# A change to a kernel

A Trainium2 kernel in Tile for eight cores. Each change is traced through the code before it is run; then its result is given, and at the end why.

## The inputs

From the reference program:

~~~python
D_MODEL = 1024
BATCH = 1
SEQ = 512
DEPTH = 1
PLE_DIM = 256
ATTN_WIDTH = D_MODEL // 2
CONV_WIDTH = D_MODEL - ATTN_WIDTH
ATTN_HEAD_DIM = 64
N_ATTN_HEADS = ATTN_WIDTH // (2 * ATTN_HEAD_DIM)
ATTN_V_DIM = 2 * ATTN_HEAD_DIM
QK_COLS = N_ATTN_HEADS * 2 * ATTN_HEAD_DIM
V_COLS = N_ATTN_HEADS * ATTN_V_DIM
IN_COLS = 2 * QK_COLS + V_COLS + 2 * CONV_WIDTH
CONV_KERNEL = 31
ROPE_THETA = 10000.0
Q_BLOCK = 128
N_PEER_HEADS = 8
N_KEYS = 128
N_EXPERTS = N_KEYS * N_KEYS
PEER_TOPK = 16
PEER_QUERY_DIM = 256
PEER_HALF = PEER_QUERY_DIM // 2
PEER_CHUNK = 128
EPS = 1e-6
kernel_name = "hymba_conv_diffattn_peer_ple"
_drawn_inputs = setup_float32
def setup_float32(seed: int = 0) -> dict:
    key = jax.random.key(0)
    ks = jax.random.split(key, 24)
    f32 = jnp.float32
    nrm = lambda k, shape, s: jax.random.normal(k, shape, f32) * s
    gain = lambda k, shape: 1.0 + 0.02 * jax.random.normal(k, shape, f32)
    L, D = DEPTH, D_MODEL
    return {
        "x": nrm(ks[0], (BATCH, SEQ, D), 1.0),
        "p": nrm(ks[1], (DEPTH, BATCH, SEQ, PLE_DIM), 1.0),
        "attn_norm_g": gain(ks[2], (L, D)),
        "w_in": nrm(ks[3], (L, D, IN_COLS), D ** -0.5),
        "lambda_q1": nrm(ks[4], (L, ATTN_HEAD_DIM), 0.1),
        "lambda_k1": nrm(ks[5], (L, ATTN_HEAD_DIM), 0.1),
        "lambda_q2": nrm(ks[6], (L, ATTN_HEAD_DIM), 0.1),
        "lambda_k2": nrm(ks[7], (L, ATTN_HEAD_DIM), 0.1),
        "subln_g": gain(ks[8], (L, ATTN_V_DIM)),
        "conv_w": nrm(ks[9], (L, CONV_KERNEL, CONV_WIDTH), CONV_KERNEL ** -0.5),
        "conv_b": nrm(ks[10], (L, CONV_WIDTH), 0.02),
        "conv_ln_g": gain(ks[11], (L, CONV_WIDTH)),
        "conv_ln_b": nrm(ks[12], (L, CONV_WIDTH), 0.02),
        "w_out": nrm(ks[13], (L, D, D), D ** -0.5),
        "ffn_norm_g": gain(ks[14], (L, D)),
        "peer_wq": nrm(ks[15], (L, D, N_PEER_HEADS * PEER_QUERY_DIM), D ** -0.5),
        "peer_keys": nrm(ks[16], (L, 2, N_KEYS, PEER_HALF), PEER_HALF ** -0.5),
        "peer_u": nrm(ks[17], (L, N_EXPERTS, D), D ** -0.5),
        "peer_v": nrm(ks[18], (L, N_EXPERTS, D), N_PEER_HEADS ** -0.5),
        "ple_norm_g": gain(ks[19], (L, D)),
        "ple_w_gate": nrm(ks[20], (L, D, D), D ** -0.5),
        "ple_w_proj": nrm(ks[21], (L, PLE_DIM, D), PLE_DIM ** -0.5),
        "final_norm_g": gain(ks[22], (D,)),
    }
def setup_float32(seed=0):
    import zlib
    import numpy as np
    out = dict(_drawn_inputs(seed))
    spreads = {}
    factors = {'subln_g': 8.811,
     'conv_ln_g': 10.033,
     'conv_ln_b': 19.228,
     'ffn_norm_g': 7.935,
     'ple_norm_g': 200.0,
     'final_norm_g': 22.378}
    for name, (base, spread) in spreads.items():
        noise = np.random.default_rng([zlib.crc32(name.encode()), seed]).standard_normal(out[name].shape)
        drawn = base * np.exp(spread * noise) if base else spread * noise
        out[name] = __import__('jax').numpy.asarray(drawn.astype(out[name].dtype))
    for name, factor in factors.items():
        out[name] = (out[name] * factor).astype(out[name].dtype)
    return out
def setup_inputs():
    return {k: jnp.asarray(v).astype(jnp.bfloat16) for k, v in setup_float32(0).items()}
~~~

## The kernel

This version passes the check below. Parts that the changes do not touch are left out, as marked.

~~~python
import numpy as np
import ml_dtypes
import concourse.bass as bass
from concourse import mybir
AL = mybir.AluOpType
AF = mybir.ActivationFunctionType
BF = mybir.dt.bfloat16
F32 = mybir.dt.float32
F16 = mybir.dt.float16
U32 = mybir.dt.uint32
AX = mybir.AxisListType
RG = [list(range(8))]
# ... lines 13 to 23 left out
def _tables():
# ... lines 25 to 37 left out
    pair = np.zeros((128, 128), np.float32)
    for a in range(128):
        for b in range(128):
            pair[a, b] = 1.0 if a % 32 == b % 32 else 0.0
    cb = np.concatenate([sel.reshape(128, 64), iot, ir, pair], axis=1).astype(bf)
    codes = []
    for i0, ni, nj in CAND:
        for i in range(i0, i0 + ni):
            for j in range(nj):
                codes.append(i * 16 + j)
    cu = np.concatenate([np.arange(128), np.array(codes)]).astype(np.uint32)
    cu = np.tile(cu[None], (128, 1))
    sc = np.zeros((2, 128, 3), np.float32)
    for s in range(2):
        sc[s, :, 0] = s
        sc[s, :, 1] = 1 - s
        sc[s, :, 2] = 0.0 if s else -BIG
    return tab, cb, cu, sc
CAND = [(0, 1, 16), (1, 1, 8), (2, 2, 5), (4, 4, 3), (8, 8, 1)]
NU = 8
NC = sum(a * b for _, a, b in CAND)
def kernel(tc, ins, outs):
    nc = tc.nc
    V, S, P, T, Y = nc.vector, nc.scalar, nc.gpsimd, nc.tensor, nc.sync
# ... lines 62 to 67 left out
    def after(ins_, other):
        tc.add_manual_dep(ins_.ins, other.ins.name,
                          mybir.DependencyInfo(mybir.DependencyClass.Sync, mybir.DependencyReason.DATA),
                          reason="hold a bulk load back")
    queue = []
    def bulk(out, in_, hold=None):
        d = Y.dma_start(out=out, in_=in_)
        if hold is not None:
            after(d, hold)
        elif len(queue) >= 3:
            after(d, queue[-3])
        queue.append(d)
    def exch(dst, src, pattern, gather=False, **sizes):
        with tc.collective(replica_groups=RG, shared_outs=[dst], sems=1) as cc:
            kw = dict(repeat=pattern) if gather else dict(rearrange=pattern)
            inc = cc.remote_dma_broadcast_einops(dst, src, remote_sem=cc.sems[0], sizes=sizes or None, **kw)
            cc.wait_inc(cc.sems[0], inc, acquire=[dst])
    with tc.sbuf_pool(name="const", bufs=1) as cp, \
# ... lines 86 to 92 left out
        def put(shape, dt=BF):
            return ps.tile(list(shape), dt, name="ut", tag="ut", bufs=2)
        def psm(shape, dt=F32, name="sm"):
            return ps.tile(list(shape), dt, name=name, tag="acc", bufs=2)
        UT = bp.tile([128, 8, 2048], BF, name="UT")
        wo = bp.tile([128, 8, 1024], BF, name="wo", tag="wog")
# ... lines 99 to 109 left out
        cu = cp.tile([128, 128 + NC], U32, name="cu")
        ip = cp.tile([128, 256], BF, name="ip")
        ident, perm = ip[:, 0:128], ip[:, 128:256]
        tri = cp.tile([128, 128], BF, name="tri")
# ... lines 114 to 116 left out
        id2 = cp.tile([128, 64], BF, name="id2")
        wz = cp.tile([128, 256], BF, name="wz")
        id16 = cp.tile([128, 128], F16, name="id16")
        pair, identf = cf[:, 0:128], cf[:, 128:256]
        ones = cp.tile([128, 128], F32, name="ones")
        onesb = cp.tile([128, 1], BF, name="onesb")
        epst = cp.tile([128, 4], F32, name="epst")
        mhalf = cp.tile([128, 4], F32, name="mhalf")
# ... lines 125 to 127 left out
        gT = cp.tile([128, 32], F32, name="gT")
        lnT = gT[:, 24:32]
        gB = cp.tile([128, 2, 256], BF, name="gB")
# ... lines 131 to 135 left out
        sc = cp.tile([128, 3], F32, name="sc")
        cbb = cp.tile([128, 1], BF, name="cbb")
        cbf = cp.tile([128, 1], F32, name="cbf")
        V.memset(oneb[:], 1.0)
        V.memset(wz[:].bitcast(U32), 0)
        P.affine_select(out=ident, in_=oneb[:], pattern=[[1, 128]], compare_op=AL.is_equal, fill=0.0, base=0, channel_multiplier=-1)
        P.affine_select(out=tri[:], in_=wz[:, 0:128], pattern=[[-1, 128]], compare_op=AL.is_ge, fill=-BIG, base=0, channel_multiplier=1)
        V.memset(mhalf[:], -0.5)
        V.memset(epst[:], EPS)
        V.memset(vrow2[:].bitcast(U32), 0)
        V.memset(ones[:], 1.0)
        V.memset(onesb[:], 1.0)
        def pw(ms, nm):
            rs = cp.tile(list(ms.shape), F32, name="rs" + nm)
            P.tensor_tensor(rs[:], ms, mhalf[: ms.shape[0], : ms.shape[1]], AL.pow)
            return rs
        def rstd_from(ss, scale, nm):
            ms = cp.tile([ss.shape[0], ss.shape[1]], F32, name="ms" + nm)
            V.tensor_scalar(ms[:], ss, scale, EPS, AL.mult, AL.add)
            return pw(ms[:], nm)
        uv = ins["peer_u"][0].rearrange("(a p) f -> p a f", p=128)
        ur = [None] * 16
        def load_u(a, hold=None):
            ur[a] = bp.tile([128, 1024], BF, name="uv%d" % a, tag="uv", bufs=16)
            bulk(ur[a][:], uv[:, a], hold)
        ucount = [0]
        def ugrp(n, eng, deep=False):
            for _ in range(n):
                a = ucount[0]
                ucount[0] += 1
                pu = pmm("ut2", (128, 8, 128), BF) if deep and a % 2 else put([128, 8, 128])
                for k in range(8):
                    T.transpose(pu[:, k], ur[a][:, k * 128:(k + 1) * 128], ident)
                dst = UT[:, :, a * 128:(a + 1) * 128]
                if eng == "S" or (eng == "B" and a % 2):
# ... lines 171 to 176 stand in the diff
            tab = pa.tile([128, 4, 97], F16, name="tab")
            tabx = pa.tile([128, 4, 257], F16, name="tabx")
            ctr = pa.tile([128, 4, 257], F16, name="ctr")
            mk = pa.tile([128, 512], BF, name="mk")
            U = pa.tile([128, 544], BF, name="U")
            xv = ins["x"][0]
            for b in range(2):
                Y.dma_start(out=xs[:, b], in_=xv[b * 128:b * 128 + 128, :])
            pid = Y.partition_id()
            s_ = pid % 2
            h_ = pid // 2
            for b in range(2, 4):
                Y.dma_start(out=xs[:, b], in_=xv[b * 128:b * 128 + 128, :])
            S.dma_start(out=tab[:], in_=tab_d[:, :, :])
            P.dma_start(out=vrow[0:8], in_=ins["attn_norm_g"][0].rearrange("(k p) -> k p", p=128))
            S.activation(junk0[:], mhalf[:], AF.Square)
            for i in range(2):
                o = 128 + 64 * i
                V.tensor_copy(ip[:, o:o + 32], ip[:, o - 96:o - 64])
                V.tensor_copy(ip[:, o + 32:o + 64], ip[:, o - 128:o - 96])
            V.tensor_copy(id16[:], ident)
# ... lines 198 to 203 stand in the diff
                src = ip if src is None else src
                for i in range(n):
                    T.matmul(warm[:], src[:, 0:128], src[:, 0:256], start=True, stop=True)
            keep_warm(6, wz)
            s_pe = T.partition_id() % 2
            keep_warm(4, wz)
            Y.dma_start(out=vrow2[0:15], in_=ins["conv_w"][0].rearrange("k c -> (k c)")[0:1920].rearrange("(k p) -> k p", p=128))
            Y.dma_start(out=vrow2[15:16, 0:64], in_=ins["conv_w"][0, 30:31, :])
            Y.dma_start(out=vrow2[16:20], in_=ins["conv_ln_g"][0].rearrange("(k p) -> k p", p=128))
            Y.dma_start(out=vrow2[20:24], in_=ins["conv_ln_b"][0].rearrange("(k p) -> k p", p=128))
            wv = ins["w_in"][0].rearrange("(k p) c -> p k c", p=128)
            Y.dma_start(out=W[:, :, 128:256], in_=wv[:, :, bass.ds(h_ * 128 + 512, 128)])
            Y.dma_start(out=W[:, :, 0:128], in_=wv[:, :, bass.ds(h_ * 128, 128)])
            Y.dma_start(out=sc[:], in_=sc_d[bass.ds(s_, 1), :, :].rearrange("o p b -> (o p) b"))
# ... lines 218 to 232 stand in the diff
            rsx = pa.tile([128, 4], F32, name="rsx")
            junk = pa.tile([128, 1024], BF, name="junk")
            junk2 = pa.tile([128, 1024], BF, name="junk2")
            aT = pa.tile([128, 8, 512], BF, name="aT")
            cs = pa.tile([128, 2, 512], F16, name="cs")
            rr = pa.tile([128, 512], F16, name="rr")
# ... lines 239 to 243 left out
            vt = pa.tile([128, 4, 128], BF, name="vt")
            D = pa.tile([128, 16, 64], BF, name="D")
# ... lines 246 to 248 left out
            on = pa.tile([128, 2, 128], BF, name="on")
            ys = pa.tile([128, 256], BF, name="ys")
            kyr = pa.tile([128, 2, 128], BF, name="kyr")
            pes = []
            pts = {}
            korder = (0, 4, 1, 5, 2, 6, 3, 7)
            def transpose_x(b):
                for hk in range(2):
                    if b % 2 == 0:
                        pts[b // 2, hk] = put([128, 4, 256]) if b < 2 else pmm("pt", (128, 4, 256), BF)
# ... lines 259 to 272 stand in the diff
                V.scalar_tensor_tensor(junk2[:], xs[:, b], 1.0 / 1024, xs[:, b], AL.mult, AL.mult, accum_out=ss[:, b:b + 1])
            def sq_half(b):
                S.activation(junk[:, 0:512], xs[:, b, 0:512], AF.Square, scale=0.03125, accum_out=ss[:, b:b + 1])
# ... lines 276 to 283 stand in the diff
                for b in (2 * hb, 2 * hb + 1):
                    V.tensor_scalar(ctr[:, b], tabx[:, b], rsx[:, b:b + 1], None, AL.mult)
            def proj(out, c0, c1, toks, ks_=korder):
                for k in ks_:
                    T.matmul(out, W[:, k, c0:c1], aT[:, k, toks], start=k == 0, stop=k == 7)
            def tables(hb):
                csP = put([128, 2, 256], F32)
                for b in (2 * hb, 2 * hb + 1):
                    t = (b % 2) * 128
                    for dst, lt in ((csP[:, 0, t:t + 128], ctr[:, b, 0:128]), (csP[:, 1, t:t + 128], ctr[:, b, 128:256]),
                                    (rrP[:, b * 128:b * 128 + 128], ctr[:, b, 256:257].to_broadcast([128, 128]))):
                        T.matmul(dst, lt, id16[:], start=True, stop=True)
                S.copy(cs[:, :, hb * 256:hb * 256 + 256], csP[:])
            def rot(tb, src, c0):
                n = src.shape[-1]
                V.tensor_tensor(u1[:, c0:c0 + n], src, tb[:, 0], AL.mult)
                V.tensor_tensor(u2[:, c0:c0 + n], src, tb[:, 1], AL.mult)
            def rope(out, c0):
                n = out.shape[-1]
                T.matmul(out, ident, u1[:, c0:c0 + n], start=True, stop=False)
# ... lines 304 to 349 stand in the diff
            rot(cs[:, :, bass.ds(s_dv * 256, 256)], pq[:], 0)
# ... lines 351 to 362 stand in the diff
            def v_mm(b):
                for k in range(8):
                    T.matmul(pvv[:, b], aT[:, k, b * 128:(b + 1) * 128], W[:, k, 256:384], start=k == 0, stop=k == 7)
            def score_mm(b, c, tile):
                T.matmul(tile[:, 0:384 + 128 * b], qk[c * 64:c * 64 + 64, b * 128:(b + 1) * 128], qk[c * 64:c * 64 + 64, 256:640 + 128 * b], start=True, stop=True)
            def soft(b, c, tile):
# ... lines 369 to 371 left out
                V.tensor_tensor_reduce(sm[:, 0:n], tile[:, 0:n], mk[:, 512 - n:512] if b == 0 else mk[:], -0.125 / 256, 3.0e38, AL.add, AL.min, mx[:, i:i + 1])
                pe = pa.tile([128, 512], BF, name="pe", bufs=4)
                S.activation(pe[:, 0:n], sm[:, 0:n], AF.Exp, bias=mx[:, i:i + 1], scale=-1.0, accum_out=zz[:, i:i + 1])
                pes.append(pe)
            pS = [pmm("pS"), put([128, 512], F32), pmm("pS"), pmm("pS")]
            for i in range(3):
                score_mm(i // 2, i % 2, pS[i])
            v_mm(0)
            soft(0, 0, pS[0])
            V.scalar_tensor_tensor(U[0:64, 30:542], th[:], 1.0, pccn[0:64, :], AL.add, AL.mult)
# ... lines 382 to 417 stand in the diff
                V.tensor_tensor(rz[:, 2 * b + 1:2 * b + 2], rz[:, 2 * b + 1:2 * b + 2], nlam[:], AL.mult)
                dgp = pa.tile([128, 2, 128], BF, name="dgp", bufs=2)
                for c in range(2):
                    V.tensor_scalar(dgp[:, c], ident, rz[:, 2 * b + c:2 * b + c + 1], None, AL.mult)
# ... lines 422 to 427 left out
            so = pa.tile([128, 2], F32, name="so")
            mso = pa.tile([128, 2], F32, name="mso")
            ro = pa.tile([128, 2], F32, name="ro")
            def pv_mm(b, pcT):
                pO = pmm("pO", (128, 128))
# ... lines 433 to 441 stand in the diff
            dg1 = combine(1)
            S.copy(pcT0[:, 0:3], pT0[:, 0:3])
            pT1 = pmm("pT1", (128, 4, 128))
            pcT1 = tr_p(1, dg1, pT1)
            S.copy(pcT1[:], pT1[:])
            yF = pa.tile([128, 4, 2, 32], BF, name="yF")
            V.tensor_copy(yF[0:64], yR[:, 0::2])
            V.tensor_copy(yF[64:128], yR[:, 1::2])
# ... lines 450 to 455 stand in the diff
                    T.matmul(pst[:, w:w + 1], src[:, k], onesb[:], start=k == 0, stop=k == 3)
            oTs = pa.tile([128, 256], BF, name="oTs")
            pTo = ptp([128, 256])
            st = pa.tile([64, 4], F32, name="st")
            V.tensor_scalar(st[:, 0:2], pst[:], 1.0 / 512, None, AL.mult)
            V.scalar_tensor_tensor(st[:, 2:3], st[:, 0:1], st[:, 0:1], st[:, 1:2], AL.mult, AL.subtract)
            rl = rstd_from(st[:, 2:3], -1.0, "ln")
# ... lines 463 to 492 stand in the diff
            oTv = oT[:].rearrange("p (h s) i -> p h (s i)", s=2)
# ... lines 494 to 506 stand in the diff
            sh = pa.tile([128, 2], F32, name="sh")
            hn = pa.tile([128, 2, 256], BF, name="hn")
            rh = []
# ... lines 510 to 525 stand in the diff
                src = pht[c][:].rearrange("p b (q t) -> p q b t", q=4)
                dst = mTs[c][:].rearrange("p q (b t) -> p q b t", b=2)
                if c:
                    S.copy(dst, src)
                else:
                    V.tensor_copy(dst, src)
            with tc.collective(replica_groups=RG, shared_outs=[t[:] for t in mT], sems=4) as cc:
                incs = [cc.remote_dma_broadcast_einops(mT[i][:], mTs[i // 2][:, i % 2 * 2:i % 2 * 2 + 2], remote_sem=cc.sems[i], repeat="R p q t -> S p R q t") for i in range(4)]
                for i in range(4):
                    cc.wait_inc(cc.sems[i], incs[i], acquire=[mT[i][:]])
            pk = ptp([128, 256])
# ... lines 537 to 543 stand in the diff
            po = pb.tile([64, 256], BF, name="po")
            mvq = [mT[i][:].rearrange("p r q (j i) -> p q j r i", j=4) for i in range(4)]
            mvc = [[mvq[2 * c + q // 2][:, q % 2] for q in range(4)] for c in range(2)]
            ks = [(c, q, 2 * q + c) for c in range(2) for q in range(4)]
            qT = pb.tile([128, 2, 512], BF, name="qT", tag="yr", bufs=2)
# ... lines 549 to 556 left out
            for c in range(2):
                for hb in range(2):
                    sl = slice(hb * 256, hb * 256 + 256)
                    if c == 0:
                        S.copy(qT[:, c, sl], pqs[c][:, sl])
                    else:
                        V.tensor_copy(qT[:, c, sl], pqs[c][:, sl])
            ugrp(1, "S")
            for a in range(NU + 1, 16):
                load_u(a, first if a == NU + 1 else None)
            VV = []
            vv = ins["peer_v"][0].rearrange("(a p) f -> p a f", p=128)
            for b in range(2):
                Y.dma_start(out=po[b * 32:b * 32 + 32], in_=ins["p"][0, 0][bass.ds(pid * 32 + b * 256, 32), :])
            bulk(wp[:], ins["ple_w_proj"][0].rearrange("(k p) c -> p k c", p=128))
            for a in range(16):
                t = bp.tile([128, 1024], BF, name="uv%d" % (a + 16), tag="uv", bufs=16)
                bulk(t[:], vv[:, a])
                VV.append(t)
            wgv = ins["ple_w_gate"][0].rearrange("(k p) c -> p k c", p=128)
            for k in range(8):
                bulk(wg[:, k], wgv[:, k])
            Y.dma_start(out=fing[:], in_=ins["final_norm_g"].rearrange("(q c) -> q c", q=4)[:, None, :].to_broadcast([4, 32, 256]))
            psc = []
            for b in range(2):
# ... lines 582 to 585 left out
                psc.append(pscore)
            sps = []
            for b in range(2):
                sp = pb.tile([128, 2, 2, 128], F32, name="sp", tag="ysd", bufs=2)
                V.scalar_tensor_tensor(sp[:].rearrange("p a c n -> p (a c) n").bitcast(U32), psc[b][:].rearrange("p a c n -> p (a c) n").bitcast(U32),
                                       0xFFFFFF80, cu[:, None, 0:128].to_broadcast([128, 4, 128]), AL.bitwise_and, AL.bitwise_or)
                sps.append(sp)
            gA = pb.tile([128, 16, 512], BF, name="gA")
            def a_tile(e):
                pA = pmm("pA")
                for i, (c, q, k) in enumerate(ks):
                    T.matmul(pA[:].rearrange("p (j r i) -> p j r i", j=4, r=8), UT[:, k, e * 128:(e + 1) * 128], mvc[c][q], start=i == 0, stop=i == 7)
# ... lines 598 to 611 left out
            def topk_b(b):
                sv = svs[b]
                eu = pb.tile([128, 2, 2, 16], U32, name="eu", bufs=2)
                V.tensor_scalar(eu[:], sv[:].bitcast(U32), 127, None, AL.bitwise_and)
                cd = pb.tile([128, 2, NC], F32, name="cd", bufs=2)
                o = 0
                for i0, ni, nj in CAND:
                    V.tensor_tensor(cd[:, :, o:o + ni * nj].rearrange("p q (i j) -> p q i j", i=ni),
                                    sv[:, :, 0, i0:i0 + ni, None].to_broadcast([128, 2, ni, nj]),
                                    sv[:, :, 1, None, 0:nj].to_broadcast([128, 2, ni, nj]), AL.add)
# ... lines 622 to 624 left out
                V.scalar_tensor_tensor(cd[:].bitcast(U32), cd[:].bitcast(U32),
                                       0xFFFFFF00, cu[:, None, 128:128 + NC].to_broadcast([128, 2, NC]), AL.bitwise_and, AL.bitwise_or)
# ... lines 627 to 634 left out
                V.tensor_tensor(gd[:], ct[:], ct[:, :, 0:1].to_broadcast([128, 2, 16]), AL.subtract)
                ge = pb.tile([128, 2, 16], F32, name="ge", bufs=2)
                S.activation(ge[:], gd[:], AF.Exp)
                iu = pb.tile([128, 2, 2, 16], U32, name="iu", bufs=2)
                V.tensor_scalar(iu[:, :, 0], ct[:].bitcast(U32), 4, 15, AL.logical_shift_right, AL.bitwise_and)
                V.tensor_scalar(iu[:, :, 1], ct[:].bitcast(U32), 15, None, AL.bitwise_and)
# ... lines 641 to 643 left out
                V.tensor_tensor(oh[:], ir[:, None, :, :].to_broadcast([128, 4, 16, 16]), iff[:, :, None, :].to_broadcast([128, 4, 16, 16]), AL.is_equal)
                V.tensor_tensor(oh[:], oh[:], ef[:].rearrange("p q c r -> p (q c) r")[:, :, :, None].to_broadcast([128, 4, 16, 16]), AL.mult)
                val = pb.tile([128, 2, 3, 16], BF, name="val", bufs=2)
                with nc.allow_low_precision(reason="integers below 128 are exact in bf16"):
                    V.tensor_reduce(val[:, :, 0:2], oh[:].rearrange("p (q c) r k -> p q c k r", q=2), AX.X, AL.add)
                svs[b] = (ge, val)
            def topk_c(b):
                ge, val = svs[b]
                gz = pb.tile([128, 2], F32, name="gz", bufs=2)
                V.tensor_reduce(gz[:], ge[:], AX.X, AL.add)
                V.reciprocal(gz[:], gz[:])
                V.tensor_tensor(val[:, :, 2], ge[:], gz[:, :, None].to_broadcast([128, 2, 16]), AL.mult)
                return val
            def send_ix(val):
                pvl = ptp([48, 2, 128])
                for q in range(2):
                    T.transpose(pvl[:, q], val[:, q].rearrange("p v k -> p (v k)"), ident)
                vs = pb.tile([48, 8, 2, 16], BF, name="vs", bufs=2)
                S.copy(vs[:].rearrange("p s q i -> p q s i"), pvl[:].rearrange("p q (s i) -> p q s i", s=8))
# ... lines 663 to 665 left out
            def onehots(ix, u):
                oh1 = pb.tile([128, 128, 16], BF, name="oh1", tag="oh1", bufs=2)
                oh2 = pb.tile([128, 128, 16], BF, name="oh2", bufs=2)
                ts_ = slice(u * 16, u * 16 + 16)
                V.tensor_tensor(oh1[:], iotE[:], ix[:, 0:1, ts_].to_broadcast([128, 128, 16]), AL.is_equal)
                V.tensor_tensor(oh2[:], iotE[:], ix[:, 1:2, ts_].to_broadcast([128, 128, 16]), AL.is_equal)
                V.tensor_tensor(oh2[:], oh2[:], ix[:, 2:3, ts_].to_broadcast([128, 128, 16]), AL.mult)
                return oh1, oh2
            def g_mm(Gs, u, oh, part):
                oh1, oh2 = oh
                for t0 in range(part * 8, part * 8 + 8, 4):
                    pg = put([128, 4, 128], F32)
                    for t in range(4):
                        T.matmul(pg[:, t], oh2[:, :, t0 + t], oh1[:, :, t0 + t], start=True, stop=True)
                    S.copy(Gs[:, :, u * 16 + t0:u * 16 + t0 + 4].rearrange("p e t -> p t e"), pg[:])
            Gr = []
            def send_g(Gs):
# ... lines 683 to 689 stand in the diff
                    ugrp(1, "S")
            topk_a(0)
            a_tile(0)
            more()
            a_tile(1)
            more()
            topk_b(0)
            a_tile(2)
            more()
            topk_a(1)
            a_tile(3)
            more()
# ... lines 702 to 704 left out
            more()
            a_tile(5)
            ix0 = send_ix(val0)
            more()
            a_tile(6)
            more()
            a_tile(7)
            more()
            a_tile(8)
            more()
            oa = onehots(ix0, 0)
# ... lines 716 to 721 stand in the diff
            a_tile(10)
            g_mm(Gs0, 0, oa, 1)
            a_tile(11)
            g_mm(Gs0, 1, ob, 0)
# ... lines 726 to 731 left out
            for k in range(2):
                T.transpose(ppt[:, k], po[:, k * 128:(k + 1) * 128], ident[0:64, 0:64])
            pT2 = pb.tile([128, 2, 64], BF, name="pT2")
            S.copy(pT2[:], ppt[:])
# ... lines 736 to 742 left out
            for b in range(2):
                for k in range(2):
                    for dq in range(4):
                        T.matmul(pe_[dq * 32:dq * 32 + 32, b], pT2[:, k, b * 32:b * 32 + 32], wp[:, k, dq * 256:dq * 256 + 256],
                                 start=k == 0, stop=k == 1, tile_position=(0, dq * 32))
            eh = pb.tile([128, 2, 256], F32, name="eh", tag="oh", bufs=1)
            S.mul(eh[:], pe_[:], 0.5)
            def make_h(j):
                b, q = divmod(j, 2)
                H = pb.tile([128, 16, 8, 16], BF, name="H", bufs=2)
                for e0 in range(0, 16, 4):
                    V.tensor_tensor(H[:, e0:e0 + 4], gA[:, e0:e0 + 4, j * 128:(j + 1) * 128].rearrange("p e (r i) -> p e r i", r=8),
                                    Gr[b][:, :, e0:e0 + 4, q * 16:(q + 1) * 16].rearrange("p r e i -> p e r i"), AL.mult)
                return H
            ysd, yrr, accs = {}, {}, {}
            def y_mm(j, dh, H, e0=0, e1=16):
# ... lines 759 to 765 left out
                if e1 == 16:
                    if dh:
                        V.tensor_copy(ysd[j][:, 512:1024], pY[:])
                    else:
                        S.copy(ysd[j][:, 0:512], pY[:])
            def y_last(j, H):
                ysd[j] = [pb.tile([128, 512], BF, name="ysl%d" % c, tag=t, bufs=1) for c, t in enumerate(("Gs", "gA"))]
                for dh, c0, c1 in ((0, 0, 512), (1, 512, 768), (1, 768, 1024)):
                    pY = pmm("pY", (128, c1 - c0))
                    for e in range(16):
                        T.matmul(pY[:], H[:, e].rearrange("p r i -> p (r i)"), VV[e][:, c0:c1], start=e == 0, stop=e == 15)
                    (V.tensor_copy if c0 == 768 else S.copy)(ysd[j][dh][:, c0 - dh * 512:c1 - dh * 512], pY[:])
                    if c0 == 0:
# ... lines 779 to 786 left out
            def reduce_y(j):
                b, q = divmod(j, 2)
                if q == 0:
                    accs[b] = psm((128, 256), name="acc")
                for dq in range(4):
                    src = yrr[j][dq // 2][:, dq % 2 * 256:dq % 2 * 256 + 256] if j == 3 else yrr[j][:, dq * 256:dq * 256 + 256]
                    T.matmul(accs[b][dq * 32:dq * 32 + 32, :], sel[:, q], src,
                             start=q == 0, stop=q == 1, tile_position=(0, dq * 32))
            fb = {}
            def fin_pre(b):
                hg = pb.tile([128, 256], BF, name="hg", bufs=2)
                V.tensor_tensor(hg[:], h1[:, b], gB[:, 1], AL.mult)
                fb[b] = hg
            def fin0(b):
                hg = fb[b]
                n2 = pb.tile([128, 256], BF, name="n2", bufs=2)
                V.tensor_tensor(n2[:], accs[b][:], gB[:, 1], AL.mult)
                h2 = pb.tile([128, 256], F32, name="h2", bufs=2)
                V.tensor_tensor(h2[:], accs[b][:], h1[:, b], AL.add)
                fb[b] = (h2, n2, hg)
            def fin1(b):
                h2, n2, hg = fb[b]
                pnt = ptp([128, 2, 128], F32)
                for c in range(2):
                    T.matmul(pnt[:, c], hg[:, c * 128:(c + 1) * 128], ident, start=True, stop=False)
                    T.matmul(pnt[:, c], n2[:, c * 128:(c + 1) * 128], ident, start=False, stop=True)
                nT = pb.tile([128, 8, 32], BF, name="nT", bufs=2)
                S.copy(nT[:].rearrange("p (q c) t -> p c q t", c=2), pnt[:].rearrange("p c (q t) -> p c q t", q=4))
                jk = pb.tile([128, 256], BF, name="jk", bufs=2)
                s1 = pb.tile([128, 1], F32, name="s1", bufs=2)
                V.scalar_tensor_tensor(jk[:], h2[:], 1.0, h2[:], AL.mult, AL.mult, accum_out=s1[:])
                V.tensor_tensor(h2[:], h2[:], eh[:, b], AL.add)
                fb[b] = (h2, nT, jk, s1)
            def fin3(b):
                h2, nT, jk, s1 = fb[b]
                pgt = psm((128, 256), name="pgt")
                for k in range(8):
                    if k == 2:
                        pn = psm((128, 1), name="pn")
                        T.matmul(pn[:], pair, s1[:], start=True, stop=True)
                        ms = cp.tile([128, 1], F32, name="msp%d" % b)
                        V.tensor_scalar(ms[:], pn[:], 4.0 / 1024, 4.0 * EPS, AL.mult, AL.add)
                        r2 = pw(ms[:], "p%d" % b)
                    for dq in range(4):
                        T.matmul(pgt[dq * 32:dq * 32 + 32, :], nT[:, k], wg[:, k, dq * 256:dq * 256 + 256],
                                 start=k == 0, stop=k == 7, tile_position=(0, dq * 32))
                tg = pb.tile([128, 256], F32, name="tg", bufs=2)
                S.activation(tg[:], pgt[:], AF.Tanh, scale=r2[:])
                h3 = pb.tile([128, 256], F32, name="h3", bufs=2)
                V.tensor_tensor(h3[:], tg[:], eh[:, b], AL.mult)
                V.tensor_tensor(h3[:], h3[:], h2[:], AL.add)
                s3 = pb.tile([128, 1], F32, name="s3", bufs=2)
                V.scalar_tensor_tensor(jk[:], h3[:], 1.0, h3[:], AL.mult, AL.mult, accum_out=s3[:])
                fb[b] = (h3, s3)
            def fin4(b):
                h3, s3 = fb[b]
                pn = psm((128, 1), name="pn")
                T.matmul(pn[:], pair, s3[:], start=True, stop=True)
                r3 = rstd_from(pn[:], 1.0 / 1024, "f%d" % b)
                ofs = [pb.tile([64, 256], BF, name="of%d" % c, bufs=2) for c in range(2)]
                ogs = [pb.tile([64, 8, 256], BF, name="og%d" % c, tag="oh1", bufs=2) for c in range(2)]
                for c in range(2):
                    r = slice(c * 64, c * 64 + 64)
                    V.scalar_tensor_tensor(ofs[c][:], h3[r], r3[r], fing[r], AL.mult, AL.mult)
# ... lines 851 to 854 left out
                for dq in range(4):
                    Y.dma_start(out=outs[0][0][b * 256:(b + 1) * 256, dq * 256:dq * 256 + 256].rearrange("(r i) d -> i r d", r=8),
                                in_=ogs[dq // 2][dq % 2 * 32:dq % 2 * 32 + 32])
# ... lines 858 to 885 left out
            keep = psm((128, 256), name="warm")
# ... lines 887 to 893 left out
~~~

## The check

Each version is built for the chip and then run in the instruction-level simulator with its race detector on. The run must end, and the outputs must be finite and agree with the reference within bounds. A version can fail by a data race, a semaphore race, a deadlock, NaN or inf, wrong values, a read of memory that it has not written, or a refusal by the build. The simulator fills memory that was never written with NaN and refuses most reads of bytes that still belong to an earlier tile. Tile gives a tile its slot at its first write; tiles of one tag take their slots in the order in which the code first writes them, while other ready work may be reordered; a deadlock over slots is found when the kernel is built.

## Change 1, to the kernel above

~~~diff
--- before.py
+++ after.py
@@ -171,6 +171,15 @@
                     S.copy(dst, pu[:])
                 else:
                     V.tensor_copy(dst, pu[:])
+        def ugrp_t():
+            a = ucount[0]
+            ucount[0] += 1
+            pu = put([128, 8, 128])
+            for k in range(8):
+                T.transpose(pu[:, k], ur[a][:, k * 128:(k + 1) * 128], ident)
+            def evac(eng):
+                (S.copy if eng == "S" else V.tensor_copy)(UT[:, :, a * 128:(a + 1) * 128], pu[:])
+            return evac
         with tc.sbuf_pool(name="pa", bufs=1) as pa:
             xs = pa.tile([128, 4, 1024], BF, name="xs")
             W = pa.tile([128, 8, 512], BF, name="W")
@@ -198,6 +207,7 @@
             V.tensor_tensor(id2[:], ident[:, 0:64], ident[:, 64:128], AL.add)
             V.tensor_copy(cf[:, 128:256], ident)
             V.memset(U[:].bitcast(U32), 0)
+            V.memset(mk[:].bitcast(U32), 0)
             s_dv = V.partition_id() % 2
             warm = psm((128, 256), name="warm")
             def keep_warm(n, src=None):
@@ -218,15 +228,18 @@
             Y.dma_start(out=W[:, :, 448:512], in_=wv[:, :, bass.ds(pid * 64 + 2048, 64)])
             Y.dma_start(out=W[:, :, 384:448], in_=wv[:, :, bass.ds(pid * 64 + 1536, 64)])
             Y.dma_start(out=W[:, :, 256:384], in_=wv[:, :, bass.ds(h_ * 128 + 1024, 128)])
+            wov = ins["w_out"][0].rearrange("(k p) c -> p k c", p=128)
+            bulk(wo[:, 4], wov[:, 4])
+            load_u(0)
             for i, n in enumerate(["lambda_q1", "lambda_k1", "lambda_q2", "lambda_k2"]):
                 Y.dma_start(out=lamv[:, i], in_=ins[n][0:1, :].to_broadcast([128, 64]))
             Y.dma_start(out=slg[:], in_=ins["subln_g"][0:1, :].to_broadcast([128, 128]))
             Y.dma_start(out=cbb[0:64], in_=ins["conv_b"][0].rearrange("(c o) -> c o", o=1))
             Y.dma_start(out=cbb[64:128], in_=ins["conv_b"][0].rearrange("(c o) -> c o", o=1))
-            wov = ins["w_out"][0].rearrange("(k p) c -> p k c", p=128)
-            for k in range(4):
+            bulk(wo[:, 5], wov[:, 5])
+            load_u(1)
+            for k in (6, 7, 0, 1):
                 bulk(wo[:, k], wov[:, k])
-            load_u(0)
             ss = pa.tile([128, 4], F32, name="ss")
             sb = pa.tile([128, 4], F32, name="sb")
             msx = pa.tile([128, 4], F32, name="msx")
@@ -259,14 +272,14 @@
                     for k in range(4):
                         kk = hk * 4 + k
                         T.transpose(pts[b // 2, hk][:, k, (b % 2) * 128:(b % 2) * 128 + 128], xs[:, b, kk * 128:(kk + 1) * 128], ident)
-            def evac_x(hb, k):
-                for hk in range(2):
-                    kk = hk * 4 + k
-                    dst, src = aT[:, kk, hb * 256:hb * 256 + 256], pts[hb, hk][:, k]
-                    if hk:
-                        S.activation(dst, src, AF.Copy, scale=gT[:, kk:kk + 1])
-                    else:
-                        V.tensor_scalar(dst, src, gT[:, kk:kk + 1], None, AL.mult)
+            def evac_x(hb):
+                V.tensor_copy(aT[:, 0:4, hb * 256:hb * 256 + 256], pts[hb, 0][:])
+                S.copy(aT[:, 4:8, hb * 256:hb * 256 + 256], pts[hb, 1][:])
+            def gain_v(c0, c1):
+                for k in range(8):
+                    V.tensor_scalar(W[:, k, c0:c1], W[:, k, c0:c1], gT[:, k:k + 1], None, AL.mult)
+            def gain(c0, c1):
+                P.tensor_tensor(W[:, :, c0:c1], W[:, :, c0:c1], gT[:, 0:8, None].to_broadcast([128, 8, c1 - c0]), AL.mult)
             def sq_act(b):
                 S.activation(junk[:], xs[:, b], AF.Square, scale=0.03125, accum_out=ss[:, b:b + 1])
             def sq_dve(b):
@@ -276,8 +289,8 @@
                 V.scalar_tensor_tensor(junk2[:, 0:512], xs[:, b, 512:1024], 1.0 / 1024, xs[:, b, 512:1024], AL.mult, AL.mult, accum_out=sb[:, b:b + 1])
             def norm_x(hb):
                 r = slice(hb * 2, hb * 2 + 2)
-                if hb:
-                    P.tensor_tensor(ss[:, r], ss[:, r], sb[:, r], AL.add)
+                h = slice(hb * 2 + 1 - hb, hb * 2 + 2)
+                P.tensor_tensor(ss[:, h], ss[:, h], sb[:, h], AL.add)
                 P.tensor_tensor(msx[:, r], ss[:, r], epst[:, 0:2], AL.add)
                 P.tensor_tensor(rsx[:, r], msx[:, r], mhalf[:, 0:2], AL.pow)
             def ctab(hb):
@@ -304,46 +317,45 @@
                 T.matmul(out, perm, u2[:, c0:c0 + n], start=False, stop=True)
                 S.copy(qk[:, c0:c0 + n], out)
             sq_act(0)
-            sq_dve(1)
             P.tensor_copy(tabx[:, :, 0:128].rearrange("p b (r i) -> p b r i", r=4), tab[:, :, None, 0:32].to_broadcast([128, 4, 4, 32]))
             P.tensor_copy(tabx[:, :, 128:256].rearrange("p b (r i) -> p b r i", r=2), tab[:, :, None, 32:96].to_broadcast([128, 4, 2, 64]))
             P.tensor_copy(tabx[:, :, 256:257], tab[:, :, 96:97])
+            sq_half(1)
             norm_x(0)
-            transpose_x(0)
+            for b in range(4):
+                transpose_x(b)
             pv_ = ptp([128, 8])
             T.transpose(pv_[:], vrow[:], ident[0:8, 0:8])
+            evac_x(0)
+            sq_half(2)
+            sq_half(3)
             V.tensor_copy(gT[:, 0:8], pv_[:])
-            transpose_x(1)
-            transpose_x(2)
-            transpose_x(3)
-            for k in range(4):
-                evac_x(0, k)
-            sq_half(2)
+            norm_x(1)
             ctab(0)
-            sq_half(3)
-            norm_x(1)
             rrP = ptp([128, 512], F32)
             keep_warm(4)
             tables(0)
+            evac_x(1)
             pv2 = psm([128, 24], BF, "pv2")
             T.transpose(pv2[:], vrow2[:], ident[0:24, 0:24])
+            V.tensor_scalar(gT[:, 8:24], pv2[:, 0:16], 0.03125, None, AL.mult)
+            V.tensor_scalar(gT[:, 24:32], pv2[:, 16:24], 0.5, None, AL.mult)
+            gain_v(128, 256)
+            keep_warm(4)
+            ctab(1)
+            tables(1)
+            S.copy(rr[:], rrP[:])
+            P.tensor_tensor(D[:], id2[:, None, :].to_broadcast([128, 16, 64]), gT[:, 8:24, None].to_broadcast([128, 16, 64]), AL.mult)
+            gain(384, 512)
+            gain(256, 384)
+            V.tensor_scalar(mk[:, 256:384], mk[:, 256:384], sc[:, 2:3], None, AL.add)
+            V.tensor_scalar(mk[:, 128:256], tri[:], sc[:, 1:2], None, AL.mult)
+            V.tensor_scalar(mk[:, 384:512], tri[:], sc[:, 0:1], sc[:, 2:3], AL.mult, AL.add)
             pk = pmm("pk")
             proj(pk[:, 0:256], 128, 256, slice(0, 256))
-            S.activation(gT[:, 8:24], pv2[:, 0:16], AF.Copy, scale=0.03125)
-            S.activation(gT[:, 24:32], pv2[:, 16:24], AF.Copy, scale=0.5)
-            P.tensor_tensor(D[:], id2[:, None, :].to_broadcast([128, 16, 64]), gT[:, 8:24, None].to_broadcast([128, 16, 64]), AL.mult)
-            P.memset(mk[:, 0:128], 0.0)
-            P.memset(mk[:, 256:384], 0.0)
-            P.tensor_scalar(mk[:, 256:384], mk[:, 256:384], sc[:, 2:3], None, AL.add)
-            P.tensor_scalar(mk[:, 128:256], tri[:], sc[:, 1:2], None, AL.mult)
-            P.tensor_scalar(mk[:, 384:512], tri[:], sc[:, 0:1], sc[:, 2:3], AL.mult, AL.add)
-            for k in range(4):
-                evac_x(1, k)
-            ctab(1)
+            proj(pk[:, 256:512], 128, 256, slice(256, 512))
+            gain_v(0, 128)
             rot(cs[:, :, 0:256], pk[:, 0:256], 256)
-            tables(1)
-            S.copy(rr[:], rrP[:])
-            proj(pk[:, 256:512], 128, 256, slice(256, 512))
             pq = psm((128, 256), name="pq")
             proj(pq[:], 0, 128, bass.ds(s_pe * 256, 256))
             rot(cs[:, :, 256:512], pk[:, 256:512], 512)
@@ -351,12 +363,12 @@
             rk = pmm("rk")
             rope(rk[:, 0:256], 256)
             pcc = pmm("pcc")
-            proj(pcc[:], 384, 512, slice(0, 512), korder[0:3])
+            proj(pcc[:], 384, 512, slice(0, 512), korder[0:2])
             rope(rk[:, 256:512], 512)
-            proj(pcc[:], 384, 512, slice(0, 512), korder[3:6])
+            proj(pcc[:], 384, 512, slice(0, 512), korder[2:4])
             rq = psm((128, 256), name="rq")
             rope(rq[:], 0)
-            proj(pcc[:], 384, 512, slice(0, 512), korder[6:8])
+            proj(pcc[:], 384, 512, slice(0, 512), korder[4:8])
             V.tensor_tensor(pccn[:], pcc[:], rr[:], AL.mult)
             S.activation(th[:], pccn[64:128, :], AF.Tanh, scale=0.03125)
             pvv = put((128, 4, 128), F32)
@@ -382,36 +394,33 @@
             V.tensor_copy(U[64:128, 0:541], U[0:64, 1:542])
             soft(0, 1, pS[1])
             score_mm(1, 1, pS[3])
-            for b in range(1, 4):
-                v_mm(b)
+            v_mm(1)
             pyc = psm((128, 256), name="pyc")
             for t in range(16):
                 for b in range(2):
                     T.matmul(pyc[b * 64:b * 64 + 64, :], D[:, t], U[:, b * 256 + 2 * t:b * 256 + 2 * t + 256], start=t == 0, stop=t == 15)
             soft(1, 0, pS[2])
             soft(1, 1, pS[3])
-            V.tensor_tensor(vt[:], pvv[:], rsx[:, :, None].to_broadcast([128, 4, 128]), AL.mult)
             lj = pa.tile([128, 64], F32, name="lj")
             for i in range(2):
                 V.scalar_tensor_tensor(lj[:], lamv[:, 2 * i], 1.0, lamv[:, 2 * i + 1], AL.mult, AL.mult, accum_out=lam[:, i:i + 1])
             S.activation(lam[:], lam[:], AF.Exp)
             V.tensor_scalar(slg[:], slg[:], 0.8, None, AL.mult)
             V.tensor_copy(cbf[:], cbb[:])
-            V.tensor_scalar(ys[:], pyc[:], cbf[:], None, AL.add)
+            ysd_ = V.tensor_scalar(ys[:], pyc[:], cbf[:], None, AL.add)
             exch(yR[:], ys[:], "R (h p) (S i) -> S p R h i", h=2, S=8)
-            for k in range(4, 8):
-                bulk(wo[:, k], wov[:, k])
             Y.dma_start(out=cb[:], in_=cb_d[:, :])
+            for i, n in enumerate(["ffn_norm_g", "ple_norm_g"]):
+                Y.dma_start(out=gB[:, i], in_=ins[n][0].rearrange("(q c) -> q c", q=4)[:, None, :].to_broadcast([4, 32, 256]))
             x2 = xv.rearrange("(b t) d -> t b d", b=2)
             for dq in range(4):
                 Y.dma_start(out=xo[dq * 32:dq * 32 + 32], in_=x2[bass.ds(pid * 32, 32), :, dq * 256:dq * 256 + 256])
-            for i, n in enumerate(["ffn_norm_g", "ple_norm_g"]):
-                Y.dma_start(out=gB[:, i], in_=ins[n][0].rearrange("(q c) -> q c", q=4)[:, None, :].to_broadcast([4, 32, 256]))
-            load_u(1)
+            for k in (2, 3):
+                bulk(wo[:, k], wov[:, k], ysd_ if k == 2 else None)
+            for a in range(2, 4):
+                load_u(a)
             bulk(kyr[:], ins["peer_keys"][0].rearrange("c n d -> n c d"))
             bulk(wq[:], ins["peer_wq"][0].rearrange("(k p) c -> p k c", p=128))
-            for a in range(2, 4):
-                load_u(a)
             V.scalar_tensor_tensor(nlam[:], lam[:, 1:2], -0.2, lam[:, 0:1], AL.add, AL.subtract)
             def combine(b):
                 V.reciprocal(rz[:, 2 * b:2 * b + 2], zz[:, 2 * b:2 * b + 2])
@@ -433,9 +442,9 @@
                 for kb in range(3 + b):
                     T.matmul(pO[:], pcT[:, kb], vt[:, kb], start=kb == 0, stop=kb == 2 + b)
                 S.activation(junk[:, b * 128:b * 128 + 128], pO[:], AF.Square, scale=128 ** -0.5, accum_out=so[:, b:b + 1])
-                P.tensor_tensor(mso[:, b:b + 1], so[:, b:b + 1], epst[:, 0:1], AL.add)
-                P.tensor_tensor(ro[:, b:b + 1], mso[:, b:b + 1], mhalf[:, 0:1], AL.pow)
                 return pO
+            v_mm(2)
+            v_mm(3)
             dg0 = combine(0)
             pT0 = ptp((128, 4, 128), F32)
             pcT0 = tr_p(0, dg0, pT0)
@@ -450,6 +459,9 @@
             yv = yF[:].rearrange("p k b i -> p k (b i)")
             yq = pa.tile([128, 4, 64], BF, name="yq")
             V.tensor_tensor(yq[:], yv, yv, AL.mult)
+            V.tensor_tensor(vt[:], pvv[:], rsx[:, :, None].to_broadcast([128, 4, 128]), AL.mult)
+            u0 = ugrp_t()
+            u0("S")
             pst = psm([64, 2])
             for w, src in ((0, yv), (1, yq)):
                 for k in range(4):
@@ -463,30 +475,32 @@
             yg = pa.tile([128, 4, 64], F32, name="yg")
             dg = pa.tile([64, 2, 64], F32, name="dg")
             V.tensor_scalar(dg[:, 1], identf[0:64, 0:64], st[:, 0:1], None, AL.mult)
+            pO0 = pv_mm(0, pcT0)
+            pO1 = pv_mm(1, pcT1)
+            P.tensor_tensor(mso[:], so[:], epst[:, 0:2], AL.add)
+            P.tensor_tensor(ro[:], mso[:], mhalf[:, 0:2], AL.pow)
             pbc = psm((128, 2, 64), name="pbc")
             T.matmul(pbc[:, 1], ones[0:64, :], dg[:, 1], start=True, stop=True)
-            pO0 = pv_mm(0, pcT0)
-            pO1 = pv_mm(1, pcT1)
             V.tensor_tensor(yg[:], yv, pbc[:, 1:2, :].to_broadcast([128, 4, 64]), AL.subtract)
-            V.tensor_tensor(yg[:], yg[:], lnT[:, 0:4, None].to_broadcast([128, 4, 64]), AL.mult)
             V.tensor_scalar(dg[:, 0], identf[0:64, 0:64], rl[:], None, AL.mult)
             T.matmul(pbc[:, 0], ones[0:64, :], dg[:, 0], start=True, stop=True)
-            warm = psm((128, 256), name="warm")
-            keep_warm(8)
-            V.tensor_tensor(yg[:], yg[:], pbc[:, 0:1, :].to_broadcast([128, 4, 64]), AL.mult)
-            V.tensor_tensor(yg[:], yg[:], lnT[:, 4:8, None].to_broadcast([128, 4, 64]), AL.add)
+            V.tensor_tensor(yg[:], yg[:], lnT[:, 0:4, None].to_broadcast([128, 4, 64]), AL.mult)
+            u0 = ugrp_t()
             for b, pO in ((0, pO0), (1, pO1)):
                 V.scalar_tensor_tensor(on[:, b], pO[:], ro[:, b:b + 1], slg[:], AL.mult, AL.mult)
                 T.transpose(pTo[:, b * 128:b * 128 + 128], on[:, b], ident)
             send = S.copy(oTs[:], pTo[:])
+            V.tensor_tensor(yg[:], yg[:], pbc[:, 0:1, :].to_broadcast([128, 4, 64]), AL.mult)
+            V.tensor_tensor(yg[:], yg[:], lnT[:, 4:8, None].to_broadcast([128, 4, 64]), AL.add)
+            yt = pa.tile([128, 4, 64], F32, name="yt")
+            S.activation(yt[:], yg[:], AF.Tanh)
+            u0("S")
             exch(oT[:], oTs[:], "R p (S i) -> S p R i", S=8)
             for a in range(4, 7):
                 load_u(a, send if a == 4 else None)
             V.tensor_copy(cf[:, 0:128], cb[:, 448:576])
-            yt = pa.tile([128, 4, 64], F32, name="yt")
-            S.activation(yt[:], yg[:], AF.Tanh)
-            ugrp(2, "S")
-            keep_warm(4)
+            warm = psm((128, 256), name="warm")
+            keep_warm(7)
             yc = pa.tile([128, 4, 64], BF, name="yc")
             V.scalar_tensor_tensor(yc[:], yt[:], 1.0, yg[:], AL.add, AL.mult)
             P.tensor_copy(iotE[:], iot[:, :, None].to_broadcast([128, 128, 16]))
@@ -494,13 +508,13 @@
             phs = [pmm("ph", (128, 256)) for b in range(2)]
             for b in range(2):
                 T.matmul(phs[b][:], ident, xo[:, b], start=True, stop=False)
-            for kh in range(2):
+            for kh in (4, 0):
                 for b in range(2):
-                    for k in range(kh * 4, kh * 4 + 4):
+                    for k in range(kh, kh + 4):
                         lt = oTv[:, k] if k < 4 else yc[:, k - 4]
                         for dq in range(4):
                             T.matmul(phs[b][dq * 32:dq * 32 + 32, :], lt[:, b * 32:b * 32 + 32], wo[:, k, dq * 256:dq * 256 + 256],
-                                     start=False, stop=k == 7, tile_position=(0, dq * 32))
+                                     start=False, stop=k == 3, tile_position=(0, dq * 32))
             bulk(cu[:], cu_d[:, :])
             for a in range(7, NU + 1):
                 load_u(a)
@@ -510,16 +524,16 @@
             pss = psm([128, 2])
             for b in range(2):
                 S.activation(junk[:, b * 256:b * 256 + 256], phs[b][:], AF.Square, scale=0.03125, accum_out=sh[:, b:b + 1])
-                T.matmul(pss[:, b:b + 1], pair, sh[:, b:b + 1], start=True, stop=True)
                 V.tensor_tensor(hn[:, b], phs[b][:], gB[:, 0], AL.mult)
-                rh.append(rstd_from(pss[:, b:b + 1], 1.0, "h%d" % b))
+            T.matmul(pss[:], pair, sh[:], start=True, stop=True)
+            rh = rstd_from(pss[:], 1.0, "h")
             for b in range(2):
                 V.tensor_copy(h1[:, b], phs[b][:])
             ugrp(1, "S")
             drh = pa.tile([128, 2, 128], BF, name="drh")
             pht = [pmm("pht", (128, 2, 128)) for c in range(2)]
             for b in range(2):
-                V.tensor_scalar(drh[:, b], ident, rh[b][:], None, AL.mult)
+                V.tensor_scalar(drh[:, b], ident, rh[:, b:b + 1], None, AL.mult)
             for c in range(2):
                 for b in range(2):
                     T.matmul(pht[c][:, b], hn[:, b, c * 128:(c + 1) * 128], drh[:, b], start=True, stop=True)
@@ -537,7 +551,7 @@
             for c in range(2):
                 T.transpose(pk[:, c * 128:(c + 1) * 128], kyr[:, c], ident)
             V.tensor_copy(kyT[:].rearrange("p c n -> p (c n)"), pk[:])
-            ugrp(NU - 3, "B", deep=True)
+            ugrp(2, "B", deep=True)
         with tc.sbuf_pool(name="pb", bufs=1, reuse_waits="tile") as pb:
             wg = bp.tile([128, 8, 1024], BF, name="wg", tag="wog")
             wp = pb.tile([128, 2, 1024], BF, name="wp")
@@ -683,7 +697,7 @@
                 g = pb.tile([128, 8, 16, 32], BF, name="Gr", bufs=2)
                 exch(g[:].rearrange("p r e t -> p r (e t)"), Gs[:].rearrange("p (s e) t -> p s (e t)", s=8), "R p S f -> S p R f")
                 Gr.append(g)
-            left = [15 - NU]
+            left = [16 - 6]
             def more():
                 if left[0]:
                     left[0] -= 1
@@ -716,6 +730,7 @@
             val1 = topk_c(1)
             ob = onehots(ix0, 1)
             a_tile(9)
+            more()
             ix1 = send_ix(val1)
             Gs0 = pb.tile([128, 128, 32], BF, name="Gs", bufs=1)
             g_mm(Gs0, 0, oa, 0)
~~~

### Trace

1. Hunks in order.
   - `ugrp_t`: one `put` bank (tag ut, 2 slots) and 8 transposes, with a deferred copy to UT.
   - `V.memset(mk…)` on all 512 columns.
   - Load order: wo 4, u0, wo 5, u1, then wo 6, 7, 0, 1.
   - `evac_x` copies without gain; `gain`/`gain_v` scale W in place.
   - `norm_x` gets a new slice `h`.
   - The x phase is reordered; gT[:, 8:32] and the masks move to Vector.
   - pcc is cut as 2/2/4.
   - v_mm(2), v_mm(3) and `vt` come later; `ysd_` holds wo 2; the gB and load_u(2), load_u(3) loads move.
   - mso/ro become [128,2] operations.
   - Two `ugrp_t` calls are added; `warm` and `yt` move.
   - The w_out loop runs kh in (4, 0), stop at k==3.
   - `rh` becomes one [128,2] tile.
   - Group counts become `ugrp(2)` and `left = [10]`, with one more `more()`.

2. Does `norm_x` add only what was written? For hb=0, `slice(1, 2)`: `sq_act(0)` gives the full sum for column 0, and `sq_half(1)` writes ss[:,1] on Scalar and sb[:,1] on Vector. For hb=1, `slice(2, 4)`: `sq_half(2)` and `sq_half(3)` precede `norm_x(1)`. Column 0 of sb is never written and never read.

3. The gain. Each product W·g is needed exactly once.
   - The ranges are 128:256, 384:512, 256:384 and 0:128, which together cover 0:512 with no overlap.
   - `proj(pk…, 128, 256)` follows `gain_v(128, 256)`; `proj(pq, 0, 128)` follows `gain_v(0, 128)`; pcc follows `gain(384, 512)`; `v_mm` follows `gain(256, 384)`.
   - gT[:, 0:8] is written by `V.tensor_copy(gT[:, 0:8], pv_[:])` before all of them.
   - GpSimd operands are W and gT, both SBUF, with shape [128,8,128] on each side. The in-place overlap is element for element, so even Vector's two-port mode, which the Trainium skill (VectorE perf modes) says splits the pattern in half, reads each element before writing it.
   - Rounding W·g to bf16 replaces rounding x·g, an error of the same size.

4. PSUM in the x phase.
   - All four `transpose_x` calls come first: hb=0 takes both ut banks and hb=1 takes two `pmm` banks. Each tile is 4·256·2 = 2048 B, one bank.
   - `evac_x(0)` reads the ut tiles before `csP = put(...)` in `tables(0)`; both slots come free.
   - `evac_x(1)` reads the `pt` tiles before pk, rk and pcc are written. Even with three `pmm` slots, pk takes the third and rk a freed one. The count of `pmm` slots is in lines left out.
   - `pv_` is read into gT before rrP is first written, so one `ptp` slot would suffice.

5. Tag acc, two slots: warm, pv2, pq, rq, pyc, pst, pbc, warm, pss. The added `keep_warm(4)` after pv2 still uses the first warm. pq comes after its last matmul, so it can take that slot. Could the second warm block on pbc? It needs pst's slot, freed by the `st` operations; pss then needs warm's or pbc's, and pbc's last read `V.tensor_tensor(yg…, pbc[:, 0:1, :]…)` stands earlier. No cycle here.

6. Masks. mk is 512 bf16, viewed as 256 uint32, value 0. Columns 0:128 stay 0; 256:384 become 0 + sc[:,2]; 128:256 and 384:512 are written from tri and sc. These are the same values as in the removed GpSimd lines, and the first read is in `soft`, after them. sc is fp32 SBUF, a legal pointer scalar. D reads gT[:, 8:24] after its new Vector write; pv2 is bf16 in PSUM, read only.

7. pcc: korder[0:2] = 0,4; [2:4] = 1,5; [4:8] = 2,6,3,7. k=0 starts, k=7 stops last. The rope matmuls between them go to rk and rq, other banks.

8. pvv shares one bank among four groups. `v_mm(0)` to `v_mm(3)` each run k=0..7 without interleaving into that bank. A later `start` clears bits across the bank but no data, as the Trainium skill (PSUM) states, and finished groups need no bits. All four are written before `vt` reads pvv, and `vt` is written before `pv_mm` reads it.

9. `ugrp_t`. Before it the ut tag holds pvv and pS[1]. pS[1] was read by `soft(0, 1)` and pvv by `vt`, both ahead of the first `ugrp_t`. Its transposes read ur[0], loaded early. `u0("S")` follows at once. The second takes a=1 and is evacuated after `send`. Between them no other `put` appears, so no third tile waits. `a` and `pu` are locals of each call, so the second name `u0` binds the right tile. UT slice is [128,8,128], matching pu.

10. mso and ro. so[:,0] and so[:,1] are both written by the two `pv_mm` calls, then P adds epst[:, 0:2] and raises to mhalf. `on` reads ro[:, b:b+1] afterwards.

11. The w_out sum. The ident matmul with `start=True` covers all 128 partitions and 256 columns of each phs bank. Order of k: 4,5,6,7,0,1,2,3; `stop=k == 3` is the last. yc is written before; oT arrives through exch. wo slices loaded: 4,5,6,7,0,1,2,3, all eight. Is the hold on `ysd_` circular? That Vector operation needs pyc and cbb. cbb's DMA is issued earlier, and D and U need no load behind the hold.

12. `rh`: sh columns are both written before `T.matmul(pss[:], pair, sh[:])`, shape [128,2]. pair comes from cf, filled from cb before. rstd_from makes [128,2] tiles named msh and rsh, and mhalf[:128, :2] fits. `drh` uses rh[:, b:b+1].

13. Group counts. Two `ugrp_t`: 0, 1. `ugrp(1)`: 2. `ugrp(2, "B", deep)`: 3, 4. `ugrp(1, "S")` in pb: 5. Six are done, ten remain, `left = [16 - 6]`. Printed `more()` calls follow a_tile 0, 1, 2, 3, the left-out lines, 5, 6, 7, 8 and now 9: exactly ten. The first brings group 6, the ninth group 14, the tenth group 15. a_tile(9) reads group 9, ready after the fourth call. a_tile(15) comes after all. Loads: 0, 1, 2..3, 4..6, 7..8, 9..15, each before its transpose.

14. The later release of ur slots. VV[6]..VV[15] now wait on `more()` 1..10, where before it was VV[9]..VV[15] on 1..7. Could a needed DMA sit behind them for ever? The transposes need only ur[a], ident and a ut slot. po and wp are issued ahead, and slot order in tag uv stays ur 0..15 then VV 0..15. The first VV read in `y_mm` is after all of them. The left-out `first` holds only load_u(9), as before.

15. Weighed: the riskiest new accesses are the in-place scaling of W and the count of ten `more()` calls. The first is closed by the order of `gain(256, 384)` and `gain_v(0, 128)` before their projections, the second by the call after a_tile(9). No printed line yields a fault. What remains is the unseen slot counts and the slightly different rounding, so the forecast is a pass.

Verdict before the run: it passes the check (chance of passing: 81 in 100).

### Result

The version passed the check.

## Why change 1 passed

A near version read memory that it had not written, or went out of bounds:

~~~text
concourse.bass_interp.WorkerFailure: Worker process crashed during simulation: 1 (exit code 1), 2 (exit code 1), 3 (exit code 1), 4 (exit code 1), 5 (exit code 1), 6 (exit code 1), 7 (exit code 1), 8 (exit code 1)
Worker 1 raised RuntimeError: Attempt to read data for sbuf tensor UT_105 (id: 6) accessed memory that's uninitialized
(The other workers' errors are in this exception's `raised`, and on stderr.)
~~~

From that version to this one:

~~~diff
--- before.py
+++ after.py
@@ -731,4 +731,5 @@
             ob = onehots(ix0, 1)
             a_tile(9)
+            more()
             ix1 = send_ix(val1)
             Gs0 = pb.tile([128, 128, 32], BF, name="Gs", bufs=1)
~~~

The riskiest point is the number of transposed groups of `peer_u`. UT has 16 blocks of 128 columns, and each is written by only one group call. Before `more()` the new code makes six: two `ugrp_t()`, `ugrp(1, "S")`, `ugrp(2, "B", deep=True)` and `ugrp(1, "S")`, so groups 0 to 5. `left = [16 - 6]` allows ten more, but it is only a ceiling; each `more()` brings one group.

Without the line after `a_tile(9)` the printed text has nine calls, bringing groups 6 to 14, and block 15 (columns 1920 to 2047) is never written. The near version stopped with UT "accessed memory that's uninitialized"; the message names no instruction, so the read in `a_tile(15)` through `UT[:, k, e * 128:(e + 1) * 128]` is the likely one. The added `more()` is the tenth and writes it.

The earlier kernel did nine groups first (2, 1, `NU - 3` = 5, 1), so `15 - NU` = 7 remained, within its nine calls.

The deciding rule comes from the code's own counts and from the checker's rule on unwritten memory. What a chip would compute from the unwritten block is not run.

The trace in hindsight. The forecast was right. Step 13 decided it: six groups done, ten allowed, ten calls printed, with "the tenth group 15" as the call whose absence made the near version fail. The result settles, for this checker, the doubts of steps 4 and 5 on PSUM slots, of step 3 on rounding and of step 14 on later `uv` releases. Steps 4 and 14 leaned on left-out lines for the `pmm` slot count, `y_mm` and `first`; step 13 also assumed no further `more()` in the lines left out, which the near version's failure supports.

To carry over. When a change moves work between direct calls and a capped helper such as `more()`, count the calls actually made as well as the cap, and check that groups done plus calls reach every block that is read, before its read.
